# A change to a kernel

A Trainium2 kernel in raw Bass. Each change is traced through the code before it is run; then its result is given, and at the end why.

## The inputs

From the reference program:

~~~python
D_MODEL = 1024
BATCH = 1
SEQ = 1024
DEPTH = 2
DEC_BATCH = 8
DEC_SEQ = 1
PAST_LEN = 8192
PAGE_SIZE = 128
D_MIX = D_MODEL
S5_WIDTH = D_MIX // 4
S5_GROUP = 16
S5_GROUPS = S5_WIDTH // S5_GROUP
S5_STATE = 64
S5_DT_MIN = 1e-3
S5_DT_MAX = 1e-1
MLA_HEADS = 8
MLA_NOPE = 64
MLA_ROPE = 32
MLA_V = 64
MLA_WIDTH = MLA_HEADS * MLA_V
MLA_Q_LORA = D_MODEL // 4
MLA_KV_LORA = D_MODEL // 8
MLA_SCALE = (MLA_NOPE + MLA_ROPE) ** -0.5
ROPE_THETA = 10000.0
GLA_HEADS = 4
GLA_WIDTH = D_MIX - S5_WIDTH - MLA_WIDTH
GLA_DV = GLA_WIDTH // GLA_HEADS
GLA_DK = GLA_DV // 2
GLA_GATE_RANK = 16
GLA_GATE_NORM = 16.0
GLA_CHUNK = 64
D_FF = 11 * D_MODEL // 4
CONV_W = 3
QBLOCK = 128
RMS_EPS = 1e-6
NEG_INF = -1e30
IN_SPLITS = (S5_WIDTH, MLA_Q_LORA, MLA_KV_LORA, MLA_ROPE, GLA_HEADS * GLA_DK, GLA_HEADS * GLA_DK, GLA_WIDTH, GLA_GATE_RANK, GLA_WIDTH)
D_IN = sum(IN_SPLITS)
kernel_name = 'hymba_style_s5_mla_gla_convglu_step'
~~~

The reference program's inputs, by name, type and shape:

~~~text
x_prompt: float32 [1, 1024, 1024]
x_sample: float32 [8, 1, 1024]
cache_mla_ckv: float32 [2, 640, 128, 128]
cache_mla_krope: float32 [2, 640, 128, 32]
page_table: int32 [8, 64]
state_s5: float32 [2, 8, 16, 64, 2]
state_gla: float32 [2, 8, 4, 32, 64]
state_ffn_conv: float32 [2, 8, 2, 2816]
norm_mix_g: float32 [2, 1024]
w_in: float32 [2, 1024, 1456]
s5_a_re: float32 [2, 16, 64]
s5_a_im: float32 [2, 16, 64]
s5_log_dt: float32 [2, 16]
s5_b_re: float32 [2, 16, 64, 16]
s5_b_im: float32 [2, 16, 64, 16]
s5_c_re: float32 [2, 16, 16, 64]
s5_c_im: float32 [2, 16, 16, 64]
s5_d: float32 [2, 256]
s5_w_glu: float32 [2, 256, 256]
s5_b_glu: float32 [2, 256]
mla_q_norm_g: float32 [2, 256]
mla_w_qb: float32 [2, 256, 768]
mla_kv_norm_g: float32 [2, 128]
mla_w_uk: float32 [2, 128, 8, 64]
mla_w_uv: float32 [2, 128, 8, 64]
gla_w_gate: float32 [2, 16, 128]
gla_b_gate: float32 [2, 128]
gla_norm_g: float32 [2, 256]
w_out: float32 [2, 1024, 1024]
norm_ffn_g: float32 [2, 1024]
w_ffn_in: float32 [2, 1024, 5632]
ffn_conv_w: float32 [2, 3, 2816]
ffn_conv_b: float32 [2, 2816]
w_ffn_out: float32 [2, 2816, 1024]
norm_final_g: float32 [1024]
~~~

## The kernel

This version passes the check below. Parts that the changes do not touch are left out, as marked.

~~~python
import math
# ... lines 2 to 7 stand in the diff
ACT = mybir.ActivationFunctionType
AX = mybir.AxisListType.X
P = 128
D_MODEL = 1024
SEQ = 1024
DEPTH = 2
SAMPLES = 8
PAST_LEN = 8192
PAGE = 128
TOKENS = SEQ + SAMPLES
NSPLIT = 3
NCOL = TOKENS // NSPLIT
KT = D_MODEL // P
S5_GROUPS, S5_CH, S5_STATE = 16, 16, 64
S5_STEP = 8
S5_CHUNKS = SEQ // S5_STEP
HEADS, NOPE, ROPE, V_DIM, LATENT, Q_LORA = 8, 64, 32, 64, 128, 256
MLA_SCALE = (NOPE + ROPE) ** -0.5
GLA_HEADS, GLA_DK, GLA_DV, GLA_RANK, GLA_CHUNK = 4, 32, 64, 16, 64
GLA_NORM = 16.0
D_FF = 2816
FT = D_FF // P
# ... lines 30 to 37 left out
CONSTS = [("ident", P + 112), ("rope_swap", P), ("half_swap", P), ("causal", P), ("gla_mask", P),
          ("head_block", GLA_HEADS * GLA_DV), ("ones", P), ("chunk_reset", TOKENS), ("self_mask", SAMPLES),
          ("sign", 1), ("nsign", 1), ("quarter", 1)]
CONST_AT, _n = {}, 0
for _name, _w in CONSTS:
    CONST_AT[_name] = (_n, _w)
    _n += _w
CONST_COLS = _n
class Steps:
    def __init__(self, eng, sem, base=0):
        self.eng, self.sem, self.base, self.n = eng, sem, base, 0
    def link(self, ins):
        self.n += 1
        ins.then_inc(self.sem, 1)
        self.eng.wait_ge(self.sem, self.base + self.n)
V_MIX, V_FFN, V_FIN, V_CW, V_CB, V_D, V_BGLU, V_QN, V_KVN, V_BG, V_GN = 0, 8, 16, 24, 90, 112, 114, 116, 118, 119, 120
def n3(t):
    return t.rearrange("p (n j) -> p n j", n=NSPLIT)
class Trunk:
    def __init__(self, nc, I, O, scratch):
        self.nc, self.I, self.O, self.scratch = nc, I, O, scratch
# ... lines 59 to 67 stand in the diff
        self.vec = sb("vec", [P, 160])
        self.cbufT = sb("cbufT", [P, FT, 16])
        self.gtail = sb("gtail", [P, FT, 10])
        self.idx_f = sb("idx_f", [P, GROUPS, SAMPLES])
        self.idx_i = sb("idx_i", [P, GROUPS, SAMPLES], I32)
        self.idx_cur = sb("idx_cur", [P, 2, SAMPLES], I32)
        self.small = sb("small", [P, 64])
        self.ps = nc.alloc_psum_tensor("ps", [P, 8, 512], F32)
    def sb(self, name, shape, dt=F32):
        return self.nc.alloc_sbuf_tensor(name, shape, dt)
    def sem(self, name):
        s = self.nc.alloc_semaphore(name)
        self.sems.append(s)
        return s
    def end_stage(self):
        self.nc.clear_and_free_semaphores(self.sems)
        self.nc.all_engine_barrier()
        self.sems = []
    def C(self, name, w=None):
        a, n = CONST_AT[name]
        return self.cst[:, a:a + (w or n)]
    def T(self, i, n=1):
        return self.big[:, i * TOKENS:(i + n) * TOKENS]
    def W(self, a, n):
        return self.wring[:, a:a + n]
    def V(self, c, n=1):
        return self.vec[:, c:c + n]
    def psn(self, b):
        return self.ps[:, b:b + NSPLIT, 0:NCOL]
    def product(self, pe, bank, pairs):
        last = None
        for k, (lhsT, rhs) in enumerate(pairs):
# ... lines 100 to 105 stand in the diff
        s = "abcde"[:len(ap.shape) - 1]
        return ap[bass.ds(self.layer, 1)].rearrange(f"z {' '.join(s)} -> (z {s[0]}) {' '.join(s[1:])}")
    def setup(self):
        nc, I, ps, xT, big, vec, cst, idx_f = self.nc, self.I, self.ps, self.xT, self.big, self.vec, self.cst, self.idx_f
        ident = self.C("ident", P)
        z_load = self.sem("z_load")
        z_x = self.sem("z_x")
        z_tr = self.sem("z_tr")
        z_ev = self.sem("z_ev")
        z_dve = self.sem("z_dve")
        xrow = big[:, 0:QT * D_MODEL].rearrange("p (t d) -> p t d", t=QT)
        xsrow = big[0:SAMPLES, QT * D_MODEL:(QT + 1) * D_MODEL]
        pt_i = self.W(0, GROUPS * SAMPLES).bitcast(I32)
        with nc.Block() as block:
            @block.sync
            def _(sp):
                sp.dma_start(cst[:, :], I["consts"]).then_inc(z_load, 16)
                sp.dma_start(vec[:, V_FIN:V_FIN + KT], I["norm_final_g"].rearrange("(k p) -> p k", p=P)).then_inc(z_load, 16)
                sp.dma_start(xrow, I["x_prompt"].rearrange("b (t p) d -> p (b t) d", p=P)).then_inc(z_x, 16)
# ... lines 125 to 131 left out
            def _(pe):
# ... lines 133 to 135 left out
                for k in range(KT):
                    for half in range(2):
                        if n >= 4:
                            pe.wait_ge(z_ev, n - 3)
                        for t in range(4):
                            last = pe.transpose(ps[:, n % 4, t * P:(t + 1) * P],
                                                xrow[:, half * 4 + t, k * P:(k + 1) * P], ident)
                        last.then_inc(z_tr, 1)
                        n += 1
                for k in range(KT):
                    last = pe.transpose(ps[:, 4, k * 8:k * 8 + 8], xsrow[:, k * P:(k + 1) * P], ident[0:SAMPLES, 0:SAMPLES])
                last.then_inc(z_tr, 1)
            @block.scalar
            def _(act):
                n = 0
                for k in range(KT):
                    for half in range(2):
                        act.wait_ge(z_tr, n + 1)
                        act.activation(xT[:, k, half * 512:half * 512 + 512], ps[:, n % 4, :], ACT.Copy).then_inc(z_ev, 1)
                        n += 1
                act.wait_ge(z_tr, n + 1)
                act.activation(xT[:, :, SEQ:TOKENS], ps[:, 4, 0:64].rearrange("p (k b) -> p k b", b=8), ACT.Copy).then_inc(z_ev, 1)
            @block.vector
            def _(dve):
                s = Steps(dve, z_dve)
# ... lines 161 to 163 left out
                dve.tensor_scalar(idx2, idx2, float(ROWS_PAGE), self.C("quarter"), ALU.mult, ALU.add).then_inc(z_dve, 1)
    def project(self):
        nc, ps, xT, hc, rstd, wring, s5par = self.nc, self.ps, self.xT, self.hc, self.rstd, self.wring, self.s5par
        L, T, V, C = self.of_layer, self.T, self.V, self.C
# ... lines 168 to 186 left out
        cols = [sum(n for _, n, _ in parts) for _, parts in tiles]
        slot = lambda m: wring[:, (m % 4) * D_MODEL:(m % 4 + 1) * D_MODEL].rearrange("p (k c) -> p k c", k=KT)
        w_in = L("w_in").rearrange("(k p) n -> p k n", p=P)
        ones, ident = C("ones"), C("ident", P)
# ... lines 191 to 198 left out
        big = self.big
# ... lines 200 to 206 left out
        craw = tmp[:, 7 * 256:9 * 256].rearrange("p (o m q) -> p o m q", o=2, m=2)
# ... lines 208 to 210 left out
        with nc.Block() as block:
            @block.gpsimd
            def _(pool):
# ... lines 214 to 216 left out
                for name, src in par_in.items():
                    for half in range(2):
                        pool.dma_start(par(name)[half * 64:half * 64 + 64, :], src).then_inc(a_s5in, 16)
                        n += 1
                pool.dma_start(par("DT"), L("s5_log_dt").partition_broadcast(P)).then_inc(a_s5in, 16)
                b_re, b_im = (L(x).rearrange("g p c -> p g c") for x in ("s5_b_re", "s5_b_im"))
                for half, (x, y) in enumerate(((b_re, b_im), (b_im, b_re))):
                    pool.dma_start(B[half * 64:half * 64 + 64], x).then_inc(a_s5in, 16)
                    pool.dma_start(Bsw[half * 64:half * 64 + 64], y).then_inc(a_s5in, 16)
                c_re, c_im = (L(x).rearrange("g c p -> (g c) p") for x in ("s5_c_re", "s5_c_im"))
                for m in range(2):
                    for o, (x, y) in enumerate(((c_re, c_im), (c_im, c_re))):
                        pool.dma_start(craw[:, o, m, 0:64], x[m * P:(m + 1) * P]).then_inc(a_s5in, 16)
                        pool.dma_start(craw[:, o, m, 64:128], y[m * P:(m + 1) * P]).then_inc(a_s5in, 16)
                for dst, name, k in ((V_FFN, "norm_ffn_g", KT), (V_D, "s5_d", 2), (V_BGLU, "s5_b_glu", 2),
                                     (V_QN, "mla_q_norm_g", 2), (V_KVN, "mla_kv_norm_g", 1), (V_BG, "gla_b_gate", 1),
                                     (V_GN, "gla_norm_g", 2), (V_CB, "ffn_conv_b", FT)):
                    pool.dma_start(V(dst, k), L(name).rearrange("(k p) -> p k", p=P)).then_inc(a_s5in, 16)
                for i in range(3):
                    pool.dma_start(V(V_CW + FT * i, FT), L("ffn_conv_w")[i].rearrange("(k p) -> p k", p=P)).then_inc(a_s5in, 16)
            S5_IN = 16 * (5 + 4 + 8 + 8 + 3)
            @block.sync
            def _(sp):
                sp.dma_start(V(V_MIX, KT), L("norm_mix_g").rearrange("(k p) -> p k", p=P)).then_inc(a_vec, 16)
                for m, (_, parts) in enumerate(tiles):
                    if m >= 4:
                        sp.wait_ge(a_mm, m - 3)
                    for src, n, at in parts:
                        sp.dma_start(slot(m)[:, :, at:at + n], w_in[:, :, src:src + n]).then_inc(a_w[m % 4], 16)
            @block.tensor
            def _(pe):
# ... lines 248 to 254 left out
                for m, (dst, parts) in enumerate(tiles):
                    loaded[m % 4] += 16 * len(parts)
                    pe.wait_ge(a_w[m % 4], loaded[m % 4])
                    if m == 0:
                        pe.wait_ge(a_h, KT)
# ... lines 260 to 270 left out
            def _(act):
                for k in range(KT):
                    act.activation(hc[:, k, :], xT[:, k, :], ACT.Square).then_inc(a_sq, 1)
                act.wait_ge(a_var, 1)
                act.activation(rstd[:, :], rstd[:, :], ACT.Sqrt).then_inc(a_sd, 1)
# ... lines 276 to 284 left out
                for m, (dst, _) in enumerate(tiles):
                    act.wait_ge(a_mm, m + 1)
                    act.activation(n3(T(dst)[0:cols[m], :]), self.psn(3 * (m % 2))[0:cols[m]], ACT.Copy).then_inc(a_ev, 1)
# ... lines 288 to 290 left out
            def _(dve):
                s = Steps(dve, a_dve)
                dve.wait_ge(a_stat, 1)
                dve.tensor_scalar(n3(rstd[:, :]), self.psn(3), 1.0 / D_MODEL, EPS, ALU.mult, ALU.add).then_inc(a_var, 1)
# ... lines 295 to 300 left out
                TT, TS = dve.tensor_tensor, dve.tensor_scalar
                dve.wait_ge(a_s5in, S5_IN)
                dve.sem_inc(a_s5z, 1)
# ... lines 304 to 321 left out
                dve.sem_inc(a_s5z, 1)
# ... lines 323 to 369 left out
    def s5(self):
        nc, ps, hc, big = self.nc, self.ps, self.hc, self.big
        L, T, V, C, W, par = self.of_layer, self.T, self.V, self.C, self.W, self.par
        ident, half_swap = C("ident", P), C("half_swap")
# ... lines 374 to 421 left out
        with nc.Block() as block:
            @block.sync
            def _(sp):
                sp.dma_start(wglu, L("s5_w_glu").rearrange("(k p) c -> p k c", p=P)).then_inc(b_in, 16)
                sp.dma_start(hraw, L("state_s5").rearrange("b g p r -> (b g) (p r)")).then_inc(b_in, 16)
# ... lines 427 to 442 left out
                for m in range(2):
                    rows = sy[m * P:(m + 1) * P]
                    sp.dma_start(yT[:, m, 0:SEQ].rearrange("p (t k) -> p t k", t=S5_STEP), rows[:, :, SAMPLES:YW]).then_inc(b_yt, 16)
                    sp.dma_start(yT[:, m, SEQ:TOKENS], rows[:, 0, 0:SAMPLES]).then_inc(b_yt, 16)
                sp.wait_ge(b_hrow, 2)
                sp.dma_start(L("new_s5_sample").rearrange("b g p r -> (b g) (p r)"), hrow[:, 0, :]).then_inc(b_out, 16)
                sp.dma_start(L("new_s5_prompt").rearrange("b g p r -> (b g) (p r)"), hrow[0:16, 1, :]).then_inc(b_out, 16)
# ... lines 450 to 455 left out
            def _(pe):
# ... lines 457 to 465 left out
                for t in range(S5_STEP):
                    if t == 6:
                        pe.wait_ge(b_ke, 2)
                    bank = (5, 6, 7, 1)[t // 2]
                    at = 16 * (S5_STEP - 1 - t)
# ... lines 471 to 500 left out
                pe.transpose(ps[0:16, 6, P:2 * P], h1[:, 0:16], ident).then_inc(b_ht, 1)
                pe.wait_ge(b_ge, 4)
                pe.wait_ge(b_ye, 6)
                for m in range(2):
                    self.product(pe, 3 * m, [(wglu[:, k, m * P:(m + 1) * P], yT[:, k, :]) for k in range(2)]).then_inc(b_g, 1)
            @block.scalar
            def _(act):
                for m in range(2):
                    act.activation(uP[:, m, 0:SEQ].rearrange("p (s k) -> p s k", s=S5_STEP),
                                   T(m)[:, 0:SEQ].rearrange("p (k s) -> p s k", s=S5_STEP), ACT.Copy).then_inc(b_u, 1)
                    act.activation(uP[:, m, SEQ:TOKENS], T(m)[:, SEQ:TOKENS], ACT.Copy).then_inc(b_u, 1)
                act.wait_ge(b_k, 1)
                act.activation(kst, ps[:, 0, 0:256], ACT.Copy).then_inc(b_ke, 1)
                for q in range(4):
                    act.wait_ge(b_k, 2 + q)
                    act.activation(W1T[:, 4 * q:4 * q + 4, :].rearrange("p g q -> p (g q)"), ps[:, 1 + q, :], ACT.Copy).then_inc(b_ke, 1)
                for i, bank in enumerate((5, 6, 7, 1)):
                    act.wait_ge(b_k, 6 + i)
                    act.activation(Tm[:, :, 2 * i:2 * i + 2, :], ps[:, bank, :].rearrange("p (t g c) -> p g t c", t=2, g=16),
                                   ACT.Copy).then_inc(b_ke, 1)
# ... lines 521 to 523 left out
                act.activation(hd[:, 1, 0:64], hraw.rearrange("p (q r) -> p r q", r=2)[:, 1, :], ACT.Copy).then_inc(b_hd, 1)
# ... lines 525 to 542 left out
            def _(dve):
                s = Steps(dve, b_dve)
                STT, TT = dve.scalar_tensor_tensor, dve.tensor_tensor
# ... lines 546 to 595 left out
    def gla(self):
        nc, ps, hc, big = self.nc, self.ps, self.hc, self.big
        L, T, V, C, W = self.of_layer, self.T, self.V, self.C, self.W
        ident, gmask, hblock = C("ident", P), C("gla_mask"), C("head_block")
# ... lines 600 to 627 left out
        at = [0]
# ... lines 629 to 639 left out
        st = take(8)
# ... lines 641 to 646 left out
        with nc.Block() as block:
# ... lines 648 to 779 left out
            def _(dve):
                s = Steps(dve, c_dve)
                TT, TS, STT = dve.tensor_tensor, dve.tensor_scalar, dve.scalar_tensor_tensor
# ... lines 783 to 851 left out
    def mla_keys(self):
        nc, ps, rstd, big = self.nc, self.ps, self.rstd, self.big
        L, T, V, C, W = self.of_layer, self.T, self.V, self.C, self.W
        ident, ones, swap = C("ident", P), C("ones"), C("rope_swap")
# ... lines 856 to 870 left out
        with nc.Block() as block:
# ... lines 872 to 929 left out
            def _(dve):
                TT, TS, STT = dve.tensor_tensor, dve.tensor_scalar, dve.scalar_tensor_tensor
# ... lines 932 to 948 left out
    def mla_prompt(self):
        nc, ps, hc = self.nc, self.ps, self.hc
        L, T, V, C, W = self.of_layer, self.T, self.V, self.C, self.W
        ident, swap, causal = C("ident", P), C("rope_swap"), C("causal")
# ... lines 953 to 980 left out
        st = W(1152, 16)
# ... lines 982 to 990 left out
        with nc.Block() as block:
# ... lines 992 to 1013 left out
            def _(pe):
                pe.sem_inc(e_mm, PRODUCTS)
                with pe.Fori(0, TURNS) as i:
                    pe.wait_ge(e_wq, i * 112 + 112)
                    pe.wait_ge(e_cat, i + 1)
                    pe.transpose(ps[:, 6, 0:P], wuk, ident).then_inc(e_mm, 1)
                    self.product(pe, 0, [(wqn[:, k, :], T(9 + k)) for k in range(2)]).then_inc(e_mm, 1)
                    self.product(pe, 3, [(wqr[:, k, :], T(9 + k)) for k in range(2)]).then_inc(e_mm, 1)
                    pe.wait_ge(e_ev, i * 4 + 2)
                    self.product(pe, 0, [(swap, qraw)]).then_inc(e_mm, 1)
                    pe.wait_ge(e_uk, i + 1)
                    self.product(pe, 3, [(wukT[:, 0, :], qn)]).then_inc(e_mm, 1)
                    pe.wait_ge(e_rot, i + 1)
                    self.product(pe, 0, [(wukT[:, 1, :], qn)]).then_inc(e_mm, 1)
# ... lines 1028 to 1039 left out
                    def transposes(u):
                        z, q = units[u]
                        pe.wait_ge(e_pn, i * NU + (u + 1))
                        for g in range(banks_of[u]):
                            at = first_bank[u] + g
                            if at >= 2:
                                pe.wait_ge(e_te, i * NBK + (at - 1))
# ... lines 1047 to 1072 left out
            def _(act):
                with act.Fori(0, TURNS) as i:
                    for n, (dst, bank) in enumerate(((qn, 0), (qraw, 3), (qlat[0], 3), (qlat[1], 0))):
                        act.wait_ge(e_mm, (i + 1) * PRODUCTS + (2, 3, 5, 6)[n])
                        act.activation(n3(dst), self.psn(bank), ACT.Copy).then_inc(e_ev, 1)
                    def exponentials(u):
# ... lines 1079 to 1083 left out
                        act.activation(prob[u % 2][:, 0:n], ps[:, 2 * (u % 2):2 * (u % 2) + 2, :].rearrange("p b n -> p (b n)")[:, 0:n],
                                       ACT.Exp, bias=st[:, u % 2:u % 2 + 1], scale=MLA_SCALE,
                                       accum_out=st[:, 2 + u % 2:3 + u % 2]).then_inc(e_p, 1)
                    def output(u):
                        z, q = units[u]
                        act.wait_ge(e_o, i * NU + (u + 1))
                        act.activation(olat[z][:, q * P:(q + 1) * P], ps[:, 6 + u % 2, 0:P], ACT.Copy).then_inc(e_oe, 1)
# ... lines 1091 to 1097 left out
            def _(dve):
                TT, TS = dve.tensor_tensor, dve.tensor_scalar
                dve.memset(wukT, 0.0).then_inc(e_cat, 1)
                dve.wait_ge(e_cat, 1)
                with dve.Fori(0, TURNS) as i:
# ... lines 1103 to 1110 left out
                    TT(qrot, qrot, tmp, ALU.add).then_inc(e_rot, 1)
# ... lines 1112 to 1117 left out
                    def maxima(u):
# ... lines 1119 to 1121 left out
                        two = ps[:, 2 * (u % 2):2 * (u % 2) + 2, :].rearrange("p b n -> p (b n)")
# ... lines 1123 to 1126 left out
                        TS(st[:, u % 2:u % 2 + 1], st[:, 6 + u % 2:7 + u % 2], -MLA_SCALE, None, ALU.mult).then_inc(e_nb, 1)
                    def reciprocals(u):
# ... lines 1129 to 1131 left out
                        dve.reciprocal(st[:, 4 + u % 2:5 + u % 2], st[:, 2 + u % 2:3 + u % 2]).then_inc(e_r, 1)
                    def copies(u):
                        z, q = units[u]
                        for g in range(banks_of[u]):
                            at = first_bank[u] + g
                            w = (min(4 * g + 4, q + 1) - 4 * g) * P
                            dve.wait_ge(e_t, i * NBK + (at + 1))
                            if u >= 2:
                                dve.wait_ge(e_o, i * NU + (u - 1))
                            dve.tensor_copy(pT[u % 2][:, 4 * g * P:4 * g * P + w], ps[:, 4 + at % 2, 0:w]).then_inc(e_te, 1)
# ... lines 1142 to 1157 left out
    def mla_sample(self):
        nc, ps, hc, big = self.nc, self.ps, self.hc, self.big
        L, T, V, C, W = self.of_layer, self.T, self.V, self.C, self.W
        ident = C("ident", P)
# ... lines 1162 to 1182 left out
        at = [0]
# ... lines 1184 to 1200 left out
        st = take(16)[0:64]
# ... lines 1202 to 1211 left out
        with nc.Block() as block:
            @block.sync
            def _(sp):
                sp.dma_start(wuv, L("mla_w_uv").rearrange("l h n -> l (h n)")).then_inc(f_wuv, 16)
            @block.gpsimd
            def _(pool):
# ... lines 1218 to 1220 left out
                def gather(g, slot, first):
                    if not first:
                        pool.wait_ge(f_sc, g)
                    pool.tensor_copy(self.idx_cur[:, slot, :].unsqueeze(1), self.idx_i[:, bass.ds(g, 1), :]).then_inc(f_idx, 1)
                    pool.wait_ge(f_idx, g + 2)
                    for b in range(SAMPLES):
# ... lines 1227 to 1230 left out
                        at = bass.IndirectOffsetOnAxis(self.idx_cur[:, slot, b:b + 1].bitcast(U32), 0)
                        pool.indirect_dma_start(KB[slot][b], None, ckv_rows, at).then_inc(f_k[slot][b], 16)
                        pool.indirect_dma_start(RB[slot][b], None, krope_rows, at).then_inc(f_k[slot][b], 16)
# ... lines 1234 to 1242 left out
            def _(pe):
                x = ps[0:64, 4, 0:SAMPLES]
                pe.matmul(x, W(1024, 64), self.ckv_s, start=True, stop=False)
                pe.matmul(x, W(1088, 64)[0:ROPE], self.kpe_s, start=False, stop=True).then_inc(f_self, 1)
                pe.wait_ge(f_sd, 3)
                pe.transpose(ps[0:8, 6, 0:64], px, ident[0:64, 0:64]).then_inc(f_self, 1)
# ... lines 1249 to 1279 left out
                def values(g, slot):
                    made, free = pe.to_reg(g + 3), pe.to_reg(g + 1)
                    pe.wait_ge(f_q, 2)
                    pe.wait_ge(f_p, made)
                    pe.wait_ge(f_pte, free)
# ... lines 1285 to 1304 left out
                pe.transpose(ps[:, 6, 0:64], out, ident[0:64, 0:64]).then_inc(f_self, 1)
# ... lines 1306 to 1311 left out
            def _(act):
                act.sem_inc(f_kte, 2)
                act.wait_ge(f_sd, 2)
                act.activation(px, px, ACT.Exp, bias=nm[1], scale=MLA_SCALE, accum_out=lsum).then_inc(f_sd, 1)
                def keys(g):
                    for b in range(SAMPLES):
                        act.wait_ge(f_kt, 8 * g + (b + 1))
                        act.wait_ge(f_s, 8 * g + (b + 1))
                        act.activation(ktb[b % 2], ps[:, b % 2, :], ACT.Copy).then_inc(f_kte, 1)
# ... lines 1321 to 1331 left out
                act.activation(oT, ps[:, 6, 0:64], ACT.Copy).then_inc(f_end, 1)
            @block.vector
            def _(dve):
                TT, TS, STT = dve.tensor_tensor, dve.tensor_scalar, dve.scalar_tensor_tensor
                for sem, n in ((f_rte, 2), (f_s, 2), (f_sc, 1), (f_p, 2), (f_pt, 2), (f_pte, 1), (f_pv, 8), (f_oc, 1)):
                    dve.sem_inc(sem, n)
# ... lines 1338 to 1341 left out
                TS(m[1], mx, MLA_SCALE, None, ALU.mult).then_inc(f_sd, 1)
                TS(nm[1], mx, -MLA_SCALE, None, ALU.mult).then_inc(f_sd, 1)
# ... lines 1344 to 1358 left out
                def maxima(g, slot, s):
                    dve.wait_ge(f_sc, g + 2)
                    s.link(dve.reduce_max(mx, ps[0:64, 4 + slot, :], AX))
                    s.link(TS(m[slot], mx, MLA_SCALE, m[1 - slot], ALU.mult, ALU.max))
                    TS(nm[slot], m[slot], -1.0, None, ALU.mult).then_inc(f_nm, 1)
# ... lines 1364 to 1368 left out
                def sums(g, slot, s):
                    dve.wait_ge(f_p, g + 3)
                    s.link(STT(lsum, lsum, alpha[slot], rs[slot], ALU.mult, ALU.add))
                def update(g, slot):
                    dve.wait_ge(f_pv, 8 * g + 16)
                    STT(out, out, alpha[slot], ps[0:64, 7, 0:P], ALU.mult, ALU.add).then_inc(f_oc, 1)
# ... lines 1375 to 1381 left out
                s = Steps(dve, f_dve, 2)
# ... lines 1383 to 1386 left out
                with dve.Fori(0, GR // 2 - 1) as i:
                    s = Steps(dve, f_dve, i * 6 + FIRST)
                    group(2 * i + 1, 1, s)
                    group(2 * i + 2, 0, s)
                assert s.n == 6
                s = Steps(dve, f_dve, FIRST + 6 * (GR // 2 - 1))
# ... lines 1393 to 1396 left out
                TS(out, out, lsum, None, ALU.mult).then_inc(f_end, 1)
                dve.wait_ge(f_self, 5)
                v = ps[:, 5, 0:64].rearrange("p (t z b) -> p t z b", z=2, b=8)
                for z in range(2):
                    rows = slice(64 * z, 64 * z + 64)
                    dve.tensor_copy(hc[rows, 2:6, SEQ:TOKENS], v[rows, :, z, :])
    def project_out(self):
        nc, xT, hc = self.nc, self.xT, self.hc
# ... lines 1405 to 1407 left out
        w_out = self.of_layer("w_out").rearrange("(k p) n -> p k n", p=P)
        slot = lambda m: self.W(m * D_MODEL, D_MODEL).rearrange("p (k c) -> p k c", k=KT)
        with nc.Block() as block:
            @block.sync
            def _(sp):
                with sp.Fori(0, KT // 4) as i:
                    for m in range(4):
                        sp.wait_ge(o_mm, i * 4 + (m + 1))
                        sp.dma_start(slot(m), w_out[:, :, bass.ds(i * 512 + m * P, P)]).then_inc(o_w[m], 16)
            @block.tensor
            def _(pe):
                pe.sem_inc(o_mm, 4)
                with pe.Fori(0, KT // 4) as i:
                    for m in range(4):
                        pe.wait_ge(o_w[m], i * 16 + 16)
                        pe.wait_ge(o_ev, i * 4 + (m + 1))
                        self.product(pe, 3 * (m % 2), [(slot(m)[:, k, :], hc[:, k, :]) for k in range(KT)]).then_inc(o_mm, 1)
            @block.vector
            def _(dve):
                dve.sem_inc(o_ev, 2)
                with dve.Fori(0, KT // 4) as i:
                    for m in range(4):
                        dve.wait_ge(o_mm, i * 4 + (m + 5))
# ... lines 1431 to 1493 stand in the diff
                sp.wait_ge(g_out, 48)
            @block.gpsimd
            def _(pool):
                for x in g:
                    last = pool.memset(x[:, 0:2], 0.0)
                last.then_inc(g_ce, 1)
            @block.tensor
            def _(pe):
                pe.wait_ge(g_in, 16)
                for f in range(FT):
                    last = pe.transpose(ps[:, 6, f * 16:f * 16 + 16], craw[:, f * P:(f + 1) * P], ident[0:16, 0:16])
                last.then_inc(g_ct, 1)
# ... lines 1506 to 1546 stand in the diff
                    act.activation(crow[:, 4 * q * P:4 * q * P + w], ps[0:10, 6 + q % 2, 0:w], ACT.Copy).then_inc(g_te, 1)
# ... lines 1548 to 1590 stand in the diff
        ident, ones = C("ident", P), C("ones")
        h_sq, h_st, h_var, h_sd, h_h = (self.sem(n) for n in ("h_sq", "h_st", "h_var", "h_sd", "h_h"))
        h_tr, h_ev, h_out, h_dve = (self.sem(n) for n in ("h_tr", "h_ev", "h_out", "h_dve"))
        y = big[:, 0:QT * D_MODEL].rearrange("p (t d) -> p t d", t=QT)
        ysm = big[0:SAMPLES, QT * D_MODEL:(QT + 1) * D_MODEL]
        with nc.Block() as block:
            @block.tensor
            def _(pe):
                for k in range(KT):
                    pe.wait_ge(h_sq, k + 1)
                    for n in range(NSPLIT):
                        last = pe.matmul(ps[:, 3 + n, 0:NCOL], ones, hc[:, k, n * NCOL:(n + 1) * NCOL],
                                         start=(k == 0), stop=(k == KT - 1))
                last.then_inc(h_st, 1)
                pe.wait_ge(h_h, KT)
                n = 0
                for t in range(QT + 1):
                    w = P if t < QT else SAMPLES
                    for half in range(2):
                        if n >= 2:
                            pe.wait_ge(h_ev, n - 1)
                        for k in range(4):
                            last = pe.transpose(ps[0:w, n % 2, k * P:(k + 1) * P], hc[:, 4 * half + k, t * P:t * P + w], ident)
# ... lines 1614 to 1616 left out
            def _(act):
                for k in range(KT):
                    act.activation(hc[:, k, :], xT[:, k, :], ACT.Square).then_inc(h_sq, 1)
                act.wait_ge(h_var, 1)
                act.activation(rstd[:, :], rstd[:, :], ACT.Sqrt).then_inc(h_sd, 1)
                n = 0
                for t in range(QT + 1):
                    for half in range(2):
                        act.wait_ge(h_tr, n + 1)
                        dst = y[:, t, half * 512:(half + 1) * 512] if t < QT else ysm[:, half * 512:(half + 1) * 512]
                        act.activation(dst, ps[0:P if t < QT else SAMPLES, n % 2, :], ACT.Copy).then_inc(h_ev, 1)
                        n += 1
            @block.vector
            def _(dve):
                s = Steps(dve, h_dve)
                dve.wait_ge(h_st, 1)
                dve.tensor_scalar(n3(rstd[:, :]), self.psn(3), 1.0 / D_MODEL, EPS, ALU.mult, ALU.add).then_inc(h_var, 1)
                dve.wait_ge(h_sd, 1)
                s.link(dve.reciprocal(rstd[:, :], rstd[:, :]))
                for k in range(KT):
                    dve.scalar_tensor_tensor(hc[:, k, :], xT[:, k, :], V(V_FIN + k), rstd[:, :], ALU.mult, ALU.mult).then_inc(h_h, 1)
# ... lines 1638 to 1646 left out
OUTPUTS = {
    "y_prompt": (1, SEQ, D_MODEL), "y_sample": (SAMPLES, 1, D_MODEL),
    "new_ckv_prompt": (DEPTH, 1, QT, PAGE, LATENT), "new_krope_prompt": (DEPTH, 1, QT, PAGE, ROPE),
    "new_s5_prompt": (DEPTH, 1, S5_GROUPS, S5_STATE, 2), "new_gla_prompt": (DEPTH, 1, GLA_HEADS, GLA_DK, GLA_DV),
    "new_conv_prompt": (DEPTH, 1, 2, D_FF), "new_ckv_sample": (DEPTH, SAMPLES, 1, LATENT),
    "new_krope_sample": (DEPTH, SAMPLES, 1, ROPE), "new_s5_sample": (DEPTH, SAMPLES, S5_GROUPS, S5_STATE, 2),
    "new_gla_sample": (DEPTH, SAMPLES, GLA_HEADS, GLA_DK, GLA_DV), "new_conv_sample": (DEPTH, SAMPLES, 2, D_FF),
}
def trunk(nc, I, O, scratch):
# ... lines 1656 to 1658 left out
    with nc.Fori(0, DEPTH) as layer:
# ... lines 1660 to 1664 left out
def shape_constants():
# ... lines 1666 to 1668 left out
    c["ident"][r, r] = 1
# ... lines 1670 to 1680 left out
    half = ROPE // 2
# ... lines 1682 to 1687 left out
def kernel(**inputs):
# ... lines 1689 to 1694 left out
    I = {n: nc.dram_tensor(f"in_{n}", a.shape, mybir.dt.from_np(a.dtype), kind="ExternalInput").ap() for n, a in arrays.items()}
# ... lines 1696 to 1703 left out
~~~

## The check

Each version is built for the chip and then run in the instruction-level simulator with its race detector on. The run must end, and the outputs must be finite and agree with the reference within bounds. A version can fail by a data race, a semaphore race, a deadlock, NaN or inf, wrong values, a read of memory that it has not written, or a refusal by the build. The simulator fills memory that was never written with NaN and refuses most reads of bytes that still belong to an earlier tile. The race detector takes semaphore waits and drains, with what follows from them, as order. Queue order serves between TensorE's matmuls and transposes, except in the row-tile case below; on another engine it does not order a compute instruction's write after an earlier compute instruction's read, whatever the distance. It also counts as data races, when nothing orders them, two engines on one PSUM bank and 32-partition quadrant, reads included; two matmuls from different row tiles of one tiling mode into one bank and quadrant; and two Pool instructions in which different Q7 cores both read or both write the same 16 partitions, the cores being counted from each operand's start partition. A wait on an engine's compute instruction covers its earlier compute instructions. Most reads of SBUF or PSUM bytes last written under another tensor's name are refused, padding included.

## Change 1, to the kernel above

~~~diff
--- before.py
+++ after.py
@@ -2,6 +2,7 @@
 import concourse.bass as bass
 from concourse import mybir
 F32 = mybir.dt.float32
+F32R = mybir.dt.float32r
 I32 = mybir.dt.int32
 U32 = mybir.dt.uint32
 ALU = mybir.AluOpType
@@ -59,9 +60,24 @@
         self.sems = []
         sb = self.sb
         self.xT = sb("xT", [P, KT, TOKENS])
+        base = (nc.sbuf_base + 31) // 32 * 32
         self.hc = sb("hc", [P, KT, TOKENS])
         self.big = sb("big", [P, FT * TOKENS])
         self.wring = sb("wring", [P, 3 * D_FF])
+        at = lambda name, shape, word, dt=F32R: nc.alloc_sbuf_tensor_at(name, shape, dt, offset=base + 4 * word)
+        two = lambda name, shape, words: [at(f"{name}{i}", shape, w) for i, w in enumerate(words)]
+        hidden = 3 * KT * TOKENS
+        self.streamH = at("streamH", [P, KT, TOKENS], KT * TOKENS)
+        self.streamL = at("streamL", [P, KT, TOKENS], 2 * KT * TOKENS)
+        self.stream_raw = at("stream_raw", [P, KT, TOKENS], hidden, F32)
+        self.hidH = two("hidH", [P, 2, TOKENS], (hidden, hidden + 4 * TOKENS))
+        self.hidL = two("hidL", [P, 2, TOKENS], (hidden + 2 * TOKENS, hidden + 6 * TOKENS))
+        tail = hidden + KT * TOKENS
+        self.upH = two("upH", [P, KT, P], (6176, tail))
+        self.upL = two("upL", [P, KT, P], (6176 + D_MODEL, tail + D_MODEL))
+        self.downH = two("downH", [P, D_MODEL], (tail + 2 * D_MODEL, tail + 4 * D_MODEL))
+        self.downL = two("downL", [P, D_MODEL], (tail + 3 * D_MODEL, tail + 5 * D_MODEL))
+        assert tail + 6 * D_MODEL <= KT * TOKENS + FT * TOKENS + 3 * D_FF
         self.cst = sb("cst", [P, CONST_COLS])
         self.rstd = sb("rstd", [P, TOKENS])
         self.s5par = sb("s5par", [P, 40, S5_GROUPS])
@@ -100,6 +116,16 @@
             for n in range(NSPLIT):
                 last = pe.matmul(self.ps[0:lhsT.shape[1], bank + n, 0:NCOL], lhsT, rhs[:, n * NCOL:(n + 1) * NCOL],
                                  start=(k == 0), stop=(k == len(pairs) - 1))
+        return last
+    def split_product(self, pe, bank, terms, ready=None):
+        last = None
+        for k, (wh, wl, xh, xl) in enumerate(terms):
+            if ready:
+                ready(k)
+            for i, (w, x) in enumerate(((wh, xh), (wl, xh), (wh, xl))):
+                for n in range(NSPLIT):
+                    last = pe.matmul(self.ps[:, bank + n, 0:NCOL], w, x[:, n * NCOL:(n + 1) * NCOL],
+                                     start=(k == 0 and i == 0), stop=(k == len(terms) - 1 and i == 2))
         return last
     def of_layer(self, name):
         ap = self.I[name] if name in self.I else self.O[name]
@@ -1431,63 +1457,89 @@
                         x = xT[:, bass.ds(i * 4 + m, 1), :].rearrange("p o n -> p (o n)")
                         dve.tensor_tensor(n3(x), n3(x), self.psn(3 * (m % 2)), ALU.add).then_inc(o_ev, 1)
     def ffn(self):
-        nc, ps, xT, hc, big, rstd = self.nc, self.ps, self.xT, self.hc, self.big, self.rstd
-        L, T, V, C, W, vec = self.of_layer, self.T, self.V, self.C, self.W, self.vec
+        nc, ps, xT, hc, rstd = self.nc, self.ps, self.xT, self.hc, self.rstd
+        L, V, C, vec = self.of_layer, self.V, self.C, self.vec
         ident, ones = C("ident", P), C("ones")
         g_sq = self.sem("g_sq")
         g_st = self.sem("g_st")
         g_var = self.sem("g_var")
         g_sd = self.sem("g_sd")
+        g_n = self.sem("g_n")
         g_h = self.sem("g_h")
+        g_hl = self.sem("g_hl")
         g_in = self.sem("g_in")
         g_ct = self.sem("g_ct")
         g_ce = self.sem("g_ce")
         g_w = [self.sem(f"g_w{i}") for i in range(2)]
-        g_gate = self.sem("g_gate")
-        g_val = self.sem("g_val")
+        g_wh = [self.sem(f"g_wh{i}") for i in range(2)]
+        g_ws = [self.sem(f"g_ws{i}") for i in range(2)]
+        g_wo = self.sem("g_wo")
+        g_dh = self.sem("g_dh")
+        g_ds = self.sem("g_ds")
+        g_up = [self.sem(f"g_up{i}") for i in range(2)]
         g_gc = self.sem("g_gc")
         g_vc = self.sem("g_vc")
         g_conv = self.sem("g_conv")
         g_gelu = self.sem("g_gelu")
-        g_act = self.sem("g_act")
+        g_ah = self.sem("g_ah")
+        g_al = self.sem("g_al")
+        g_mm = self.sem("g_mm")
+        g_ev = self.sem("g_ev")
         g_tt = self.sem("g_tt")
         g_te = self.sem("g_te")
-        g_wo = [self.sem(f"g_wo{i}") for i in range(2)]
-        g_mm = self.sem("g_mm")
-        g_ev = self.sem("g_ev")
         g_out = self.sem("g_out")
         g_dve = self.sem("g_dve")
-        wslot = [W(i * 2 * D_MODEL, 2 * D_MODEL).rearrange("p (k c) -> p k c", k=KT) for i in range(2)]
-        base = 4 * D_MODEL
-        g = [W(base + i * (TOKENS + 2), TOKENS + 2) for i in range(2)]
-        c = [W(base + 2 * (TOKENS + 2) + i * TOKENS, TOKENS) for i in range(2)]
-        wo = [W(i * D_FF, D_FF).rearrange("p (k c) -> p k c", k=FT) for i in range(2)]
+        work = hc[:, :, :].rearrange("p m n -> p (m n)")
+        raw = [work[:, i * D_MODEL:(i + 1) * D_MODEL].rearrange("p (k c) -> p k c", k=KT) for i in range(2)]
+        raw_down = work[:, 2 * D_MODEL:3 * D_MODEL]
+        g = [work[:, 3 * D_MODEL + i * (TOKENS + 2):3 * D_MODEL + (i + 1) * (TOKENS + 2)] for i in range(2)]
+        c = work[:, 3 * D_MODEL + 2 * (TOKENS + 2):3 * D_MODEL + 2 * (TOKENS + 2) + TOKENS]
         cp = self.small[:, 0:8].rearrange("p (s i) -> p s i", s=2)
-        craw = big[0:16, 0:D_FF]
-        act_all = big[:, :].rearrange("p (f n) -> p f n", f=FT)
-        crow = hc[0:10, 0:3, :].rearrange("p m n -> p (m n)")[:, 0:D_FF]
+        craw, crow = self.big[0:16, 0:D_FF], self.big[0:10, 0:D_FF]
+        normed, sH, sL, upH, upL, downH, downL = (self.stream_raw, self.streamH, self.streamL,
+                                                  self.upH, self.upL, self.downH, self.downL)
         w_up = L("w_ffn_in").rearrange("(k p) n -> p k n", p=P)
         w_down = L("w_ffn_out").rearrange("(k p) n -> p k n", p=P)
         cbuf = self.cbufT[:, :, :].rearrange("p f (b i) -> p f b i", b=SAMPLES)
         cpar = vec[:, V_CW:V_CW + 4 * FT].rearrange("p (i f) -> p f i", i=4)
         TT_BANKS = (FT + 3) // 4
         LINKS = 4
+        PAIRS = FT // 2
+        def last_pair(i):
+            return isinstance(i, int) and i == PAIRS - 1
+        def down_parts(i):
+            if not last_pair(i):
+                return [[x[:, :] for x in part] for part in (downH, downL)]
+            return [[x[:, :, :].rearrange("p k c -> p (k c)") for x in part] for part in (upH, upL)]
+        def pipeline(eng, up, down):
+            up(0, 0)
+            with eng.Fori(0, (PAIRS - 3) // 2) as j:
+                for s in range(2):
+                    up(2 * j + (s + 1), (s + 1) % 2)
+                    down(2 * j + s, s)
+            for i in range(PAIRS - 2, PAIRS):
+                up(i, i % 2)
+                down(i - 1, (i - 1) % 2)
+            down(PAIRS - 1, (PAIRS - 1) % 2)
         with nc.Block() as block:
             @block.sync
             def _(sp):
                 sp.dma_start(craw, L("state_ffn_conv").rearrange("b i f -> (b i) f")).then_inc(g_in, 16)
+                def up_weights(f):
+                    for u in range(2):
+                        sp.wait_ge(g_ws[u], f + 1)
+                        sp.dma_start(raw[u], w_up[:, :, bass.ds(f * P + (1 - u) * D_FF, P)]).then_inc(g_w[u], 16)
+                def down_weights(f):
+                    sp.wait_ge(g_ds, f + 1)
+                    sp.dma_start(raw_down.unsqueeze(1), w_down[:, bass.ds(f, 1), :]).then_inc(g_wo, 16)
+                for f in range(3):
+                    up_weights(f)
+                with sp.Fori(0, FT - 3) as f:
+                    down_weights(f)
+                    up_weights(f + 3)
+                for f in range(FT - 3, FT):
+                    down_weights(f)
                 sp.dma_start(L("new_conv_sample")[:, 0, :], L("state_ffn_conv")[:, 1, :]).then_inc(g_out, 16)
-                with sp.Fori(0, FT // 2) as i:
-                    for s in range(2):
-                        sp.wait_ge(g_val, i * 2 + (s + 1))
-                        for half in range(2):
-                            sp.dma_start(wslot[s][:, :, half * P:(half + 1) * P],
-                                         w_up[:, :, bass.ds(i * (2 * P) + (half * D_FF + s * P), P)]).then_inc(g_w[s], 16)
-                sp.wait_ge(g_act, FT)
-                with sp.Fori(0, KT // 2) as i:
-                    for s in range(2):
-                        sp.wait_ge(g_mm, i * 2 + (s + 1))
-                        sp.dma_start(wo[s], w_down[:, :, bass.ds(i * (2 * P) + s * P, P)]).then_inc(g_wo[s], 16)
                 sp.wait_ge(g_te, TT_BANKS)
                 sp.dma_start(L("new_conv_prompt").rearrange("b i f -> (b i) f"), crow[0:2]).then_inc(g_out, 16)
                 sp.dma_start(L("new_conv_sample")[:, 1, :], crow[2:10]).then_inc(g_out, 16)
@@ -1506,41 +1558,87 @@
                 for k in range(KT):
                     pe.wait_ge(g_sq, k + 1)
                     for n in range(NSPLIT):
-                        last = pe.matmul(ps[:, 3 + n, 0:NCOL], ones, hc[:, k, n * NCOL:(n + 1) * NCOL],
+                        last = pe.matmul(ps[:, 3 + n, 0:NCOL], ones, normed[:, k, n * NCOL:(n + 1) * NCOL],
                                          start=(k == 0), stop=(k == KT - 1))
                 last.then_inc(g_st, 1)
-                pe.wait_ge(g_h, KT)
-                with pe.Fori(0, FT // 2) as i:
-                    for s in range(2):
-                        pe.wait_ge(g_w[s], i * 32 + 32)
-                        pe.wait_ge(g_gc, i * 2 + (s + 1))
-                        self.product(pe, 3, [(wslot[s][:, k, P:2 * P], hc[:, k, :]) for k in range(KT)]).then_inc(g_gate, 1)
-                        pe.wait_ge(g_vc, i * 2 + (s + 1))
-                        self.product(pe, 0, [(wslot[s][:, k, 0:P], hc[:, k, :]) for k in range(KT)]).then_inc(g_val, 1)
-                pe.wait_ge(g_act, FT)
-                for q in range(TT_BANKS):
-                    if q >= 2:
-                        pe.wait_ge(g_te, q - 1)
-                    for f in range(4 * q, min(4 * q + 4, FT)):
-                        last = pe.transpose(ps[0:10, 6 + q % 2, (f % 4) * P:(f % 4 + 1) * P], self.gtail[:, f, :], ident)
-                    last.then_inc(g_tt, 1)
-                with pe.Fori(0, KT // 2) as i:
-                    for s in range(2):
-                        pe.wait_ge(g_wo[s], i * 16 + 16)
-                        pe.wait_ge(g_ev, i * 2 + (s + 1))
-                        self.product(pe, 3 * s, [(wo[s][:, k, :], act_all[:, k, :]) for k in range(FT)]).then_inc(g_mm, 1)
+                def stream_ready(k):
+                    pe.wait_ge(g_hl, k + 1)
+                def up(i, parity):
+                    for t in range(2):
+                        f = 2 * i + t
+                        for u, (bank, free) in enumerate(((3, g_gc), (0, g_vc))):
+                            pe.wait_ge(g_ws[u], f + 2)
+                            pe.wait_ge(free, f + 1)
+                            if t == 0 and not (isinstance(i, int) and i == 0):
+                                pe.wait_ge(g_ev, 8 * i + (u - 1))
+                            self.split_product(pe, bank, [(upH[u][:, k, :], upL[u][:, k, :], sH[:, k, :], sL[:, k, :])
+                                                          for k in range(KT)],
+                                               stream_ready if isinstance(i, int) and f == 0 and u == 0 else None).then_inc(g_up[u], 1)
+                def down(i, parity):
+                    gone = 2 * i + 4 if not last_pair(i) else FT
+                    dH, dL = down_parts(i)
+                    pe.wait_ge(g_ds, 2 * i + 3)
+                    pe.wait_ge(g_al, 2 * i + 2)
+                    aH, aL = self.hidH[parity], self.hidL[parity]
+                    for n in range(KT):
+                        if n == 0:
+                            pe.wait_ge(g_gc, gone + 1)
+                        if n == 1:
+                            pe.wait_ge(g_vc, gone + 1)
+                        pe.wait_ge(g_ev, 8 * i + (n + 7))
+                        cols = slice(n * P, (n + 1) * P)
+                        self.split_product(pe, 3 * ((n + 1) % 2), [(dH[t][:, cols], dL[t][:, cols], aH[:, t, :], aL[:, t, :])
+                                                                   for t in range(2)]).then_inc(g_mm, 1)
+                def up_last(i, parity):
+                    up(i, parity)
+                    if last_pair(i):
+                        for q in range(TT_BANKS):
+                            pe.wait_ge(g_gc, FT + 1)
+                            if q >= 2:
+                                pe.wait_ge(g_te, q - 1)
+                            for f in range(4 * q, min(4 * q + 4, FT)):
+                                last = pe.transpose(ps[0:10, 6 + q % 2, (f % 4) * P:(f % 4 + 1) * P], self.gtail[:, f, :], ident)
+                            last.then_inc(g_tt, 1)
+                pipeline(pe, up_last, down)
             @block.scalar
             def _(act):
                 for k in range(KT):
-                    act.activation(hc[:, k, :], xT[:, k, :], ACT.Square).then_inc(g_sq, 1)
+                    act.activation(normed[:, k, :], xT[:, k, :], ACT.Square).then_inc(g_sq, 1)
+                def up_split(u, f):
+                    act.wait_ge(g_w[u], f * 16 + 16)
+                    act.activation(upH[u][:, :, :], raw[u], ACT.Copy).then_inc(g_wh[u], 1)
+                up_split(0, 0)
+                up_split(1, 0)
                 act.wait_ge(g_ct, 1)
                 act.activation(self.cbufT[:, :, :].rearrange("p f i -> p (f i)"), ps[:, 6, 0:FT * 16], ACT.Copy).then_inc(g_ce, 1)
                 act.wait_ge(g_var, 1)
                 act.activation(rstd[:, :], rstd[:, :], ACT.Sqrt).then_inc(g_sd, 1)
-                with act.Fori(0, FT // 2) as i:
-                    for s in range(2):
-                        act.wait_ge(g_conv, i * 2 + (s + 1))
-                        act.activation(c[s], c[s], ACT.Gelu_apprx_tanh).then_inc(g_gelu, 1)
+                for k in range(KT):
+                    act.wait_ge(g_n, k + 1)
+                    act.activation(sH[:, k, :], normed[:, k, :], ACT.Copy).then_inc(g_h, 1)
+                def up(i, parity):
+                    for t in range(2):
+                        f = 2 * i + t
+                        last = last_pair(i) and t == 1
+                        act.wait_ge(g_up[0], f + 1)
+                        if not last:
+                            up_split(0, f + 1)
+                        act.wait_ge(g_conv, f + 1)
+                        act.activation(c, c, ACT.Gelu_apprx_tanh).then_inc(g_gelu, 1)
+                        act.wait_ge(g_up[1], f + 1)
+                        if not last:
+                            up_split(1, f + 1)
+                        act.wait_ge(g_vc, f + 2)
+                        act.activation(self.hidH[parity][:, t, :], c, ACT.Copy).then_inc(g_ah, 1)
+                        if not (isinstance(i, int) and i == 0):
+                            down_split(i - 1, t)
+                    if last_pair(i):
+                        for t in range(2):
+                            down_split(i, t)
+                def down_split(i, t):
+                    act.wait_ge(g_wo, i * 32 + (16 * t + 16))
+                    act.activation(down_parts(i)[0][t], raw_down, ACT.Copy).then_inc(g_dh, 1)
+                pipeline(act, up, lambda i, parity: None)
                 for q in range(TT_BANKS):
                     act.wait_ge(g_tt, q + 1)
                     w = min(4, FT - 4 * q) * P
@@ -1548,43 +1646,67 @@
             @block.vector
             def _(dve):
                 TT, TS, STT = dve.tensor_tensor, dve.tensor_scalar, dve.scalar_tensor_tensor
-                for x, n in ((g_val, 2), (g_gc, 1), (g_vc, 1), (g_mm, 2), (g_ev, 2)):
+                for x, n in ((g_ws[0], 1), (g_ws[1], 1), (g_ds, 1), (g_gc, 1), (g_vc, 1), (g_ev, 8)):
                     dve.sem_inc(x, n)
+                def up_split(u, f):
+                    dve.wait_ge(g_wh[u], f + 1)
+                    TT(upL[u][:, :, :], raw[u], upH[u][:, :, :], ALU.subtract).then_inc(g_ws[u], 1)
+                up_split(0, 0)
+                up_split(1, 0)
                 dve.wait_ge(g_st, 1)
                 TS(n3(rstd[:, :]), self.psn(3), 1.0 / D_MODEL, EPS, ALU.mult, ALU.add).then_inc(g_var, 1)
                 dve.wait_ge(g_sd, 1)
                 s0 = Steps(dve, g_dve)
                 s0.link(dve.reciprocal(rstd[:, :], rstd[:, :]))
+                def stream_low(k):
+                    dve.wait_ge(g_h, k + 1)
+                    TT(sL[:, k, :], normed[:, k, :], sH[:, k, :], ALU.subtract).then_inc(g_hl, 1)
                 for k in range(KT):
-                    STT(hc[:, k, :], xT[:, k, :], V(V_FFN + k), rstd[:, :], ALU.mult, ALU.mult).then_inc(g_h, 1)
+                    STT(normed[:, k, :], xT[:, k, :], V(V_FFN + k), rstd[:, :], ALU.mult, ALU.mult).then_inc(g_n, 1)
+                    if k:
+                        stream_low(k - 1)
+                stream_low(KT - 1)
                 dve.wait_ge(g_ce, 2)
-                with dve.Fori(0, FT // 2) as i:
-                    for s in range(2):
-                        f = 2 * i + s
-                        st = Steps(dve, g_dve, i * (2 * LINKS) + (1 + LINKS * s))
-                        dve.tensor_copy(cp[:, s, :].unsqueeze(1), cpar[:, bass.ds(f, 1), :])
-                        dve.wait_ge(g_gate, f + 1)
-                        dve.tensor_copy(n3(g[s][:, 2:]), self.psn(3)).then_inc(g_gc, 1)
+                def up(i, parity):
+                    for t in range(2):
+                        f = 2 * i + t
+                        last = last_pair(i) and t == 1
+                        st = Steps(dve, g_dve, f * LINKS + 1)
+                        dve.tensor_copy(cp[:, t, :].unsqueeze(1), cpar[:, bass.ds(f, 1), :])
+                        dve.wait_ge(g_up[0], f + 1)
+                        dve.tensor_copy(n3(g[t][:, 2:]), self.psn(3)).then_inc(g_gc, 1)
                         dve.wait_ge(g_gc, f + 2)
-                        w = [cp[:, s, j:j + 1] for j in range(4)]
-                        dve.tensor_copy(self.gtail[:, bass.ds(f, 1), :], g[s][:, SEQ:TOKENS + 2].unsqueeze(1))
-                        st.link(TS(c[s], g[s][:, 2:], w[2], w[3], ALU.mult, ALU.add))
-                        st.link(STT(c[s][:, 0:SEQ], g[s][:, 1:SEQ + 1], w[1], c[s][:, 0:SEQ], ALU.mult, ALU.add))
-                        cs = c[s][:, SEQ:TOKENS].unsqueeze(1)
+                        w = [cp[:, t, j:j + 1] for j in range(4)]
+                        dve.tensor_copy(self.gtail[:, bass.ds(f, 1), :], g[t][:, SEQ:TOKENS + 2].unsqueeze(1))
+                        st.link(TS(c, g[t][:, 2:], w[2], w[3], ALU.mult, ALU.add))
+                        st.link(STT(c[:, 0:SEQ], g[t][:, 1:SEQ + 1], w[1], c[:, 0:SEQ], ALU.mult, ALU.add))
+                        cs = c[:, SEQ:TOKENS].unsqueeze(1)
                         st.link(STT(cs, cbuf[:, bass.ds(f, 1), :, 1], w[1], cs, ALU.mult, ALU.add))
-                        st.link(STT(c[s][:, 0:SEQ], g[s][:, 0:SEQ], w[0], c[s][:, 0:SEQ], ALU.mult, ALU.add))
+                        st.link(STT(c[:, 0:SEQ], g[t][:, 0:SEQ], w[0], c[:, 0:SEQ], ALU.mult, ALU.add))
                         STT(cs, cbuf[:, bass.ds(f, 1), :, 0], w[0], cs, ALU.mult, ALU.add).then_inc(g_conv, 1)
-                        dve.wait_ge(g_val, f + 3)
-                        h = act_all[:, bass.ds(f, 1), :].rearrange("p o n -> p (o n)")
+                        if not last:
+                            up_split(0, f + 1)
+                        dve.wait_ge(g_up[1], f + 1)
                         dve.wait_ge(g_gelu, f + 1)
-                        TT(n3(h), self.psn(0), n3(c[s]), ALU.mult).then_inc(g_vc, 1)
-                dve.wait_ge(g_vc, FT + 1)
-                dve.sem_inc(g_act, FT)
-                with dve.Fori(0, KT // 2) as i:
-                    for s in range(2):
-                        dve.wait_ge(g_mm, i * 2 + (s + 3))
-                        x = xT[:, bass.ds(i * 2 + s, 1), :].rearrange("p o n -> p (o n)")
-                        TT(n3(x), n3(x), self.psn(3 * s), ALU.add).then_inc(g_ev, 1)
+                        TT(n3(c), self.psn(0), n3(c), ALU.mult).then_inc(g_vc, 1)
+                        if not last:
+                            up_split(1, f + 1)
+                        dve.wait_ge(g_ah, f + 1)
+                        TT(self.hidL[parity][:, t, :], c, self.hidH[parity][:, t, :], ALU.subtract).then_inc(g_al, 1)
+                        if not (isinstance(i, int) and i == 0):
+                            down_split(i - 1, t)
+                    if last_pair(i):
+                        for t in range(2):
+                            down_split(i, t)
+                def down_split(i, t):
+                    dH, dL = down_parts(i)
+                    dve.wait_ge(g_dh, 2 * i + (t + 1))
+                    TT(dL[t], raw_down, dH[t], ALU.subtract).then_inc(g_ds, 1)
+                def down(i, parity):
+                    for n in range(KT):
+                        dve.wait_ge(g_mm, 8 * i + (n + 1))
+                        TT(n3(xT[:, n, :]), n3(xT[:, n, :]), self.psn(3 * ((n + 1) % 2)), ALU.add).then_inc(g_ev, 1)
+                pipeline(dve, up, down)
     def final(self):
         nc, ps, xT, hc, big, rstd = self.nc, self.ps, self.xT, self.hc, self.big, self.rstd
         C, V = self.C, self.V
~~~

### Trace

1. Hunks in order.
 - New dtype name `F32R`.
 - `__init__`: overlay tensors placed from `base`, the start of `hc`: `streamH/L`, `stream_raw`, `hidH/L`, `upH/L`, `downH/L`.
 - New `split_product`: three matmuls per term, over three banks.
 - `ffn` set-up: new semaphores, views of `hc`, and `pipeline`.
 - SP: per-`f` weight loads into `raw` and `raw_down`.
 - PE: pairs of up-products alternate with down-products on banks 0-5; the tail transposes use banks 6-7.
 - ACT: high parts, GELU, `hidH`, tail copies.
 - DVE: low parts, convolution, `hidL`, accumulation into `xT`.

2. Layout, in words from `base`. `hc` is 0-8256, `big` 8256-30960, `wring` 30960-39408. `streamH` is 8256-16512 and `streamL` 16512-24768. `stream_raw` is 24768-33024, and the four hidden tensors tile that same range. `tail` is 33024 and the last overlay ends at 39168, inside `wring`. In `hc`: raw 0-2048, `raw_down` to 3072, `g` to 5140, `c` to 6172, `upH0` 6176-7200, `upL0` 7200-8224. Nothing live overlaps by accident. The sizes of `xT`, `hc` and `big` are multiples of 32 bytes. `xT` lies below `base`.

3. Names. Are bytes read under a foreign name? `normed` is written by Square, read by PE, rewritten by STT and read by ACT and DVE, all as `stream_raw`. `hidH`, `upH` and `downH` are each read under the writing name; the last pair reads `upH` bytes rewritten through `upH`. `craw` uses `big` 0-2816, over `streamH`: ACT waits `g_ct` before any `sH` write, and PE has read `craw` by then. `crow` is written after `g_tt`, which follows every up-product on PE, and is read as `big`. Later stages rewrite `hc`, as `final` shows; the reads of other stages are partly left out.

4. Operands. Both sides of each split matmul are F32R, written by ACT Copy or a DVE subtract with F32R output. Output is fp32 with 344 columns per bank. `start` is set once per bank, at `k == 0 and i == 0`. The gate is `u=0`, column offset `D_FF`, bank 3; the value is offset 0, bank 0, as in the old halves. The product keeps three of four terms, so precision should be near fp32.

5. Up weights. `g_ws` starts at 1, and the split for f leaves f+2. SP waits f+1 before refilling `raw[u]`, so DVE's read is done; ACT's read precedes it through `g_wh`. ACT overwrites `upH[u]` for f+1 only after `g_up[u] >= f+1`, and DVE writes `upL[u]` after the same wait. PE waits `g_ws[u] >= f+2`. First trip: 2 is reached after `up_split(u, 0)`. Last: f=21 needs 23, given by the split issued during f=20. The buffers are ordered.

6. PSUM for up: `g_gc >= f+1` with initial 1 means f-1 was evicted. Before up(i), PE ran down(i-2). Its n=6 used bank 3 and n=7 bank 0. `g_ev` starts at 8; after n=6 of down(i-2) it is 8i-1, and after n=7 it is 8i. The waits `8 * i + (u - 1)` are exactly these. For i=1 they are 7 and 8, already met. The statistics in banks 3-5 are read before `g_hl` reaches 1, which PE awaits at k=0.

7. PSUM for down(i): n=0 takes bank 3 after `g_gc >= 2i+5`, the gate of f=2i+3 evicted; n=1 waits likewise on `g_vc`. Then `8i+n+7` is the eviction of n-2, or for n=0 of n=6 in the previous down. For i=10, `gone` is 22, so 23, the final count. These match.

8. Hidden buffers. Could ACT write `hidH[parity]` while down(i-2) reads it? ACT has waited `g_up[0] >= 2i+1`, and that product follows down(i-2) on PE, whose matmuls complete in order by the Trainium skill's TensorE page. DVE waits the same. PE reads after `g_al >= 2i+2`. The overlap with `normed` closes too, because up(0) waited all eight `g_hl`.

9. Down weights. `g_ds` starts at 1; SP refills `raw_down` at f+1. ACT's `down_split(i-1, t)` runs in up(i), after down(i-2). The last pair would collide with down(9) still reading `downH`; it writes `upH/upL` instead, after `g_up` of f=21 on both sides. `down_parts` gives PE the same tensors.

10. Deadlock between SP order and consumers? Processing f needs up(f+1) and ends with the split of down row f-2. SP issues down(f-2) just before up(f+1). down(f-2) waits `g_ds >= f-1`, met by the split at the end of f-1. For f=3: up(4) comes after down(1), which needs `g_ds` 2 from the split at f=2. The tail rows 19, 20, 21 follow, with splits 19, 20, 21 in sequence. DVE performs them before down(9), so PE's `g_ds >= 23` for i=10 is reached. `pipeline` covers up 1-8 in four trips, then 9 and 10; downs 0-10 each occur once.

11. `gtail`: PE waits only `g_gc >= FT + 1`, yet the copy of f=21 into `gtail` is issued after the instruction that raises it to 23. Is the transpose of f=21 unordered? It belongs to q=5, which waits `g_te >= 4`. ACT raises `g_te` only after its pipeline, where it waited `g_vc >= 23`; that DVE product comes after the `gtail` copy and the waits on the links. So the path DVE, ACT, PE orders it. For q=0 and 1, f is at most 7, long finished. ACT reaches its tail without needing PE's down(9), so `g_te` does not deadlock.

12. DVE hazards. `c` is read by `hidL`, then written by the next TS: between them DVE waits on its own `g_gc` eviction, which covers the earlier read. ACT's read of `c` is covered by `g_ah`. `cp` and `g[t]` alternate by two, and four links per f match `LINKS`. An `xT` update in pair i follows `g_mm`, whose PE product waited for the eviction covering pair i-1's write.

13. Ending: `g_te` reaches 6 before the `crow` stores; three DMAs give 48 on `g_out`. `g_ce >= 2` needs both Pool and ACT. Each weight semaphore has one DMA in flight.

14. No fault follows from the printed lines. The riskiest access is the f=21 tail transpose, closed by `pe.wait_ge(g_te, q - 1)` through ACT's `g_vc` wait. The residual doubt is in builder treatment of overlays and F32R, on which the Trainium skill says little. The expected outcome is a pass.

Verdict before the run: it passes the check (chance of passing: 79 in 100).

### Result

The version passed the check.

## Why change 1 passed

A near version deadlocked:

~~~text
DeadlockException: Deadlock detected!
simulate(): machine quiescent with 8 timeline(s) still parked — deadlock:
  Core 0: ACT waits for SP, SP waits for DVE, DVE waits for ACT.
  The program has branches, so an instruction said to be still to come may never run.
  Core 0: ACT is stuck at I-8233 (Activation, kernel.py:1609): g_w0 (Sem110) is 48 and must be >= 64. SP I-5625 (DMACopy, kernel.py:1531) adds 16 on each pass of its loop, and SP is stuck in that loop at I-9321; 2 more instructions would add to it.
[cut]
~~~

From that version to this one:

~~~diff
--- before.py
+++ after.py
@@ -1529,14 +1529,14 @@
                     for u in range(2):
                         sp.wait_ge(g_ws[u], f + 1)
-                        sp.dma_start(raw[u], w_up[:, :, bass.ds(f * P + u * D_FF, P)]).then_inc(g_w[u], 16)
+                        sp.dma_start(raw[u], w_up[:, :, bass.ds(f * P + (1 - u) * D_FF, P)]).then_inc(g_w[u], 16)
                 def down_weights(f):
                     sp.wait_ge(g_ds, f + 1)
                     sp.dma_start(raw_down.unsqueeze(1), w_down[:, bass.ds(f, 1), :]).then_inc(g_wo, 16)
-                for f in range(2):
+                for f in range(3):
                     up_weights(f)
-                with sp.Fori(0, FT - 2) as f:
+                with sp.Fori(0, FT - 3) as f:
                     down_weights(f)
-                    up_weights(f + 2)
-                for f in range(FT - 2, FT):
+                    up_weights(f + 3)
+                for f in range(FT - 3, FT):
                     down_weights(f)
                 sp.dma_start(L("new_conv_sample")[:, 0, :], L("state_ffn_conv")[:, 1, :]).then_inc(g_out, 16)
~~~

The schedule could most easily have broken in SP's single instruction stream, which interleaves two kinds of load. While f is processed, ACT runs `up_split(0, f + 1)`, so up(f+1) must already be loadable. The down split of row f-2 comes only at the end of f, in `down_split(i - 1, t)`.

With `for f in range(3):` and `up_weights(f + 3)`, the load just before up(f+1) is down row f-2. It waits `g_ds` >= f-1, which the seed of 1 and rows 0 to f-3 supply. Row f-3 is split at the end of f-1, so the wait is always met.

The near version preloaded two and used `up_weights(f + 2)`, so up(3) stood behind down row 1. That row waits `sp.wait_ge(g_ds, f + 1)`, which is 2, and needs row 0 split at the end of f=2. During f=2, ACT waits `g_w[0]` >= 3*16+16 = 64. Only up(0), up(1) and up(2) had been loaded, which is the printed 48. DVE likely waits in `up_split` for `g_wh[0]`, which ACT had not raised.

The rule comes from the Trainium skill's DMA page: a DMA's semaphore wait is held on the issuing sequencer, so a blocked load holds back those behind it.

The other changed line, `(1 - u) * D_FF`, gives u=0 the gate columns. With `u * D_FF`, gate and value weights would be exchanged. What outputs that gives was not run.

The trace in hindsight. The forecast was right. Step 10 decided it: it put down(f-2) just before up(f+1), needing `g_ds >= f-1`, met at the end of f-1. The near version's failure is exactly that relation shifted by one load. Step 4 also checked the column offset on the other changed line.



Step 3 rested partly on left-out lines for the later stages that reuse `hc`. Step 4's precision claim was an estimate, and step 14 left open how the builder treats the overlays and F32R. The result settles these three for this check; it shows nothing about a chip.

To carry over. When one DMA queue's issuer interleaves prefetches with loads that wait on a later stage, check for each trip that the load in front of the needed prefetch waits only on work that finishes before that prefetch is needed; here a prefetch depth of two deadlocked and three passed.
